# A change to a kernel

A Trainium2 kernel in raw Bass. Each change is traced through the code before it is run; then its result is given, and at the end why.

## The inputs

From the reference program:

~~~python
D_MODEL = 1024
BATCH = 1
SEQ = 2048
DEPTH = 1
HEAD_DIM = 64
ROPE_THETA = 10000.0
RMS_EPS = 1e-6
NEG_INF = -1e30
DIL_PAIRS = ((128, 1), (512, 4), (2048, 16))
DIL_HEADS = 4
DIL_TOTAL_HEADS = len(DIL_PAIRS) * DIL_HEADS
DIL_W = DIL_TOTAL_HEADS * HEAD_DIM
DIL_BLOCK = 64
SWA_Q_HEADS = 8
SWA_KV_HEADS = 2
SWA_WINDOW = 128
SWA_BLOCK = 128
SWA_QW = SWA_Q_HEADS * HEAD_DIM
SWA_KVW = SWA_KV_HEADS * HEAD_DIM
N_BRANCHES = 2
IN_SPLITS = tuple(int(v) for v in np.cumsum([DIL_W, DIL_W, DIL_W, SWA_QW, SWA_KVW, SWA_KVW, D_MODEL]))
IN_WIDTH = 3 * DIL_W + SWA_QW + 2 * SWA_KVW + N_BRANCHES * D_MODEL
MOE_GROUPS = 4
EXPERTS_PER_GROUP = 8
N_EXPERTS = MOE_GROUPS * EXPERTS_PER_GROUP
TOP_K = 2
D_EXPERT = 512
MOE_BLOCK = 128
N_MOD = 6
kernel_name = 'hybrid_dilated_swa_hmoe_adaln_encoder'
_drawn_inputs = setup_inputs
def setup_inputs(seed: int = 0) -> dict:
    key = jax.random.key(seed)
    ks = jax.random.split(key, 20)
    f32 = jnp.float32
    nrm = lambda k, shape, fan: jax.random.normal(k, shape, f32) * (fan ** -0.5)
    L, D = DEPTH, D_MODEL
    return {
        'x': jax.random.normal(ks[0], (BATCH, SEQ, D), f32),
        'c': jax.random.normal(ks[1], (BATCH, D), f32),
        'positions': jnp.broadcast_to(jnp.arange(SEQ, dtype=jnp.int32), (BATCH, SEQ)),
        'w_ada': nrm(ks[2], (L, D, N_MOD * D), D),
        'b_ada': 0.02 * jax.random.normal(ks[3], (L, N_MOD * D), f32),
        'g_mix': 1.0 + 0.05 * jax.random.normal(ks[4], (L, D), f32),
        'w_in': nrm(ks[5], (L, D, IN_WIDTH), D),
        'sink_logits': jax.random.normal(ks[6], (L, SWA_Q_HEADS), f32),
        'w_branch_a': nrm(ks[7], (L, DIL_HEADS * HEAD_DIM, D), DIL_HEADS * HEAD_DIM),
        'w_branch_b': nrm(ks[8], (L, SWA_QW, D), SWA_QW),
        'w_out': nrm(ks[9], (L, D, D), D),
        'g_ffn': 1.0 + 0.05 * jax.random.normal(ks[10], (L, D), f32),
        'w_group': nrm(ks[11], (L, D, MOE_GROUPS), D),
        'b_group': 0.01 * jax.random.normal(ks[12], (L, MOE_GROUPS), f32),
        'w_route': nrm(ks[13], (L, D, N_EXPERTS), D),
        'b_route': 0.01 * jax.random.normal(ks[14], (L, N_EXPERTS), f32),
        'w_expert_gate': nrm(ks[15], (L, N_EXPERTS, D, D_EXPERT), D),
        'w_expert_up': nrm(ks[16], (L, N_EXPERTS, D, D_EXPERT), D),
        'w_expert_down': nrm(ks[17], (L, N_EXPERTS, D_EXPERT, D), D_EXPERT),
        'g_final': 1.0 + 0.05 * jax.random.normal(ks[18], (D,), f32),
    }
def setup_inputs(seed=0):
    import zlib
    import numpy as np
    out = dict(_drawn_inputs(seed))
    spreads = {}
    factors = {'sink_logits': 8.0, 'b_group': 3.189, 'b_route': 3.824}
    for name, (base, spread) in spreads.items():
        noise = np.random.default_rng([zlib.crc32(name.encode()), seed]).standard_normal(out[name].shape)
        drawn = base * np.exp(spread * noise) if base else spread * noise
        out[name] = __import__('jax').numpy.asarray(drawn.astype(out[name].dtype))
    for name, factor in factors.items():
        out[name] = (out[name] * factor).astype(out[name].dtype)
    return out
~~~

## The kernel

This version passes the check below. Parts that the changes do not touch are left out, as marked.

~~~python
import numpy as np
import concourse.bass as bass
from concourse import mybir
from contextlib import ExitStack
F32 = mybir.dt.float32
F32R = mybir.dt.float32r
BF16 = mybir.dt.bfloat16
F16 = mybir.dt.float16
I32 = mybir.dt.int32
ALU = mybir.AluOpType
ACT = mybir.ActivationFunctionType
AX = mybir.AxisListType
ds = bass.ds
P = 128
SEQ = 2048
D = 1024
KD = D // P
TT = SEQ // P
HD = 64
HALF = HD // 2
# ... lines 21 to 23 left out
SCALE = HD ** -0.5
EPS = 1e-6
# ... lines 26 to 28 left out
E = 32
GROUPS = 4
PER_GROUP = E // GROUPS
DE = 512
KE = DE // P
BLK = 128
MAX_BLOCKS = SEQ * 2 // BLK + E
CHUNK = 512
PAD_ROWS = P
ROUND = 4
ROUNDS = SEQ // P // ROUND
FIRST_MOD = 4
LAG = ROUND + 1
# ... lines 42 to 50 stand in the diff
PASSES = 8
# ... lines 52 to 56 left out
STAT = HD + 2
OUT_K = 6
GATE_COLS = KD * 2 * P + OUT_K * P
CHUNKS = SEQ // CHUNK
TILES = CHUNK // P
NJOBS = 6
def wait(eng, sem, n):
    if not (isinstance(n, int) and n <= 0):
        eng.wait_ge(sem, n)
class Chain:
    def __init__(self, eng, sem):
        self.eng, self.sem, self.n = eng, sem, 0
# ... lines 69 to 74 left out
def two_pi_parts():
    rest, parts = 2 * np.pi, []
    for bits in (8, 10, 24):
        scale = 2.0 ** (bits - 1 - np.floor(np.log2(rest)))
# ... lines 79 to 84 left out
def body(nc, A, out, ctx):
# ... lines 86 to 94 left out
    class Plan:
        def __init__(self, at):
            self.at = at
        def __call__(self, name, shape, dt=F32):
            size = int(np.prod(shape[1:])) * {F32: 4, F32R: 4, I32: 4, BF16: 2, F16: 2}[dt]
            t = nc.alloc_sbuf_tensor_at("sb_" + name, shape, dt, offset=self.at)
            self.at += (size + 31) // 32 * 32
            return t
    base = nc.sbuf_base
# ... lines 104 to 110 stand in the diff
    hT = keep("hT", [P, KD, SEQ])
    after_hT = keep.at
# ... lines 113 to 116 left out
    cos_t = top("cos_t", [P, 3 * TT, HALF])
    sin_t = top("sin_t", [P, 3 * TT, HALF])
# ... lines 119 to 125 left out
    ang, turn = sin_t, cos_t
    m2 = Plan(after_hT)
# ... lines 128 to 133 stand in the diff
    kT_dil = m2("kT_dil", [P, SEQ + 2 * HD])
    v_dil = m2("v_dil", [P, TT + 1, P])
    kT_swa_at = m2.at
# ... lines 137 to 150 left out
    late_sum = [m2(f"late_sum{c}", [P, CHUNK]) for c in range(2)]
    late_row = m2("late_row", [1, CHUNK])
    assert m2.at <= top_start, (m2.at, top_start)
    in_swa = Plan(kT_swa_at + P * 4)
    late_bias = in_swa("late_bias", [1, CHUNK])
# ... lines 156 to 172 stand in the diff
    x_hi = [m4(f"x_hi{c}", [P, KD, CHUNK], F32R) for c in range(2)]
# ... lines 174 to 206 left out
    x_in = [m5(f"x_in{c}", [P, D]) for c in range(2)]
# ... lines 208 to 277 left out
    acc = m9("acc", [P, 2 * ROUND, D])
# ... lines 279 to 288 left out
    bank = [ctx.enter_context(nc.psum_tensor(f"bank{i}", [P, 512], F32)) for i in range(3)]
    S_ps = ctx.enter_context(nc.psum_tensor("S_ps", [P, 2, 512], F32))
    E_ps = ctx.enter_context(nc.psum_tensor("E_ps", [P, 2, 512], F32))
    O_ps = ctx.enter_context(nc.psum_tensor("O_ps", [P, 512], F32))
    PS = [bank[0], bank[1], bank[2], S_ps[:, 0, :], S_ps[:, 1, :], E_ps[:, 0, :], E_ps[:, 1, :], O_ps]
    sems = {}
    def sem(name):
        if name not in sems:
            sems[name] = ctx.enter_context(nc.semaphore(name))
        return sems[name]
# ... lines 299 to 301 left out
    block = ctx.enter_context(nc.Block())
# ... lines 303 to 324 left out
    def ring_count(e, j):
        first = 2 if j % RING >= 2 * RING - KD else 1
# ... lines 327 to 332 stand in the diff
        if isinstance(T, int) and T - after >= KD - 1 and (T - after) % KD == KD - 1 and (T - after) // KD < LATE_CHUNKS:
            return (T - after) // KD
        return None
# ... lines 336 to 359 left out
        for T in range(STEPS, STEPS + 3):
# ... lines 361 to 363 left out
    JOBS = ([(0, "b", k) for k in range(4)], [(u, "a", k) for k in range(2) for u in range(2)], [(1, "b", k) for k in range(4)],
# ... lines 365 to 367 left out
    JOB_STEP = 2
# ... lines 369 to 374 left out
    def _(sp):
        xv = A["x"].rearrange("a (t p) n -> p (a t) n", p=P)
        wq = A["w_qkv"].rearrange("n (k p) m -> p n k m", p=P)
# ... lines 378 to 389 stand in the diff
            sp.dma_start(late_w[m % 2][:].rearrange("p (a n) -> p a n", a=1), wv[:, k:k + 1, j * CHUNK:(j + 1) * CHUNK]).then_inc(sem(f"late_in{m % 2}"), 16)
        def late_offsets_in(i):
            wait(sp, sem("late_rows"), i)
            j = FIRST_MOD + i
            sp.dma_start(late_bias[:], A["b_ada"][0:1, j * CHUNK:(j + 1) * CHUNK]).then_inc(sem("g_in"), 16)
            if j // 2 == 4:
                sp.dma_start(late_gain[:], A["g_ffn"][0:1, (j % 2) * CHUNK:(j % 2 + 1) * CHUNK]).then_inc(sem("g_in"), 16)
        def late_out(i):
            sp.wait_ge(sem("late_rows"), i + 1)
            j = FIRST_MOD + i
            sp.dma_start(rows_d[j // 2:j // 2 + 1, (j % 2) * CHUNK:(j % 2 + 1) * CHUNK], late_row[:]).then_inc(sem("rows_out"), 16)
# ... lines 401 to 404 left out
            sp.dma_start(w_raw[c][:].rearrange("p (a b m) -> p a b m", a=1, b=1), wq[:, ds(n // TT, 1), ds(t // 2, 1), c * PIECE:(c + 1) * PIECE]).then_inc(sem(f"w_in{c}"), 16)
# ... lines 406 to 429 stand in the diff
            if late_piece(T) is not None and T + 1 < LATE:
                late_in(T + 1)
            if late_piece(T) is not None and T % KD == KD // 2:
# ... lines 433 to 435 left out
            if g is not None:
                S = T - 3
                s, t = (S // TT) % 2, tile_of(S)
                tok = first_token(g, t)
                for u in units(g):
                    sp.wait_ge(sem("o_done"), unit(g, S, u) + 1)
                    if g < 3:
                        d = dilation(g)
                        dst = o_dil[g:g + 1, ds(tok, P, step=d), ds(s * (2 * STAT), 2 * STAT)]
                        src = o_row[1 - c][u][:].rearrange("p h m -> p (h m)")
                        dst = dst.rearrange("a p m -> (a p) m")
                    else:
                        dst = o_swa[ds(tok, P), ds(s * 256 + u * 128, 128)].rearrange("p (h m) -> p h m", h=2)
                        src = o_row[1 - c][u][:, :, 0:HD]
# ... lines 450 to 534 left out
                sp.wait_ge(sem("gu_lo_ready"), k - RING + 1)
# ... lines 536 to 539 left out
                    sp.wait_ge(sem("gu_lo_ready"), KD * (e + 1) + j - RING + 1)
                elif isinstance(e, int) and e == 0:
                    sp.wait_ge(sem("gu_lo_ready"), KD - RING + j + 1)
                elif j < RING - KE:
                    sp.wait_ge(sem("gu_lo_ready"), KD * e + RING + j + 1)
                else:
                    sp.wait_ge(sem("dn_lo_ready"), KE * e - RING + j + 1)
# ... lines 547 to 554 left out
            sp.wait_ge(sem("dn_lo_ready"), KE * (E - 2) + k + 1)
            dn_piece(E - 1, k, (KD + k) % RING)
        sp.wait_ge(sem("dn_lo_ready"), KE * E)
        for t, row in ((gt2b, rows_d[5:6, :]), (gfb, A["g_final"].rearrange("(a n) -> a n", a=1))):
# ... lines 559 to 593 left out
    @block.gpsimd
# ... lines 595 to 601 stand in the diff
        for k in range(HALF):
            last = nc.gpsimd.memset(invf[:, k:k + 1], float(inv_freq[k]))
# ... lines 604 to 630 left out
        def lower_first(i):
# ... lines 632 to 644 stand in the diff
        for t, lo, hi in ((kT_dil, 0, HD), (kT_dil, HD + SEQ, 2 * HD + SEQ), (kT_swa, 0, P), (kT_swa, P + SEQ, 2 * P + SEQ)):
            ch(nc.gpsimd.memset(t[:, lo:hi], 0.0))
        ch(nc.gpsimd.memset(v_dil[0:HD, 0, :], 0.0))
# ... lines 648 to 720 left out
    def _(act):
        act.wait_ge(sem("c_in"), 16)
        nc.scalar.activation(c_sil[:], c_col[:], ACT.Silu).then_inc(sem("c_silu"), 1)
        def raise_tile(T, c, g):
            tok = first_token(g, tile_of(T))
            nc.scalar.activation(h_hi[c][:], hT[:, :, ds(tok, P, step=dilation(g))], ACT.Copy).then_inc(sem("h_hi_ready"), 1)
        def raise_piece(T, c):
# ... lines 728 to 731 left out
            nc.scalar.activation(w_hi[:, ds(k, 1), c * PIECE:(c + 1) * PIECE], raw, ACT.Copy).then_inc(sem("w_hi_ready"), 1)
# ... lines 733 to 761 stand in the diff
            act.wait_ge(sem("proj_done"), T + 1)
            wait(act, sem("rot_done"), T)
            t = tile_of(T)
            src = bank[c]
# ... lines 766 to 773 left out
        def step(T, c, gs, loads):
# ... lines 775 to 779 left out
            def probs_T(u):
# ... lines 781 to 783 left out
                src = E_ps[:, 0, :] if g3 < 3 else E_ps[:, :, 0:384]
                if g3 < 3:
                    src = src.rearrange("p (h w) -> p h w", h=2)
                nc.scalar.activation(eT[:, :, 0:w], src, ACT.Copy).then_inc(sem("eT_ready"), 1)
            def exponentials(u):
# ... lines 789 to 791 left out
                row = o_row[c][u]
                for h in range(2):
                    last = nc.scalar.activation(e_sb[u][:, h, 0:w], e_sb[u][:, h, 0:w], ACT.Exp, bias=row[:, h, HD:HD + 1],
                                                scale=SCALE, accum_out=row[:, h, HD + 1:HD + 2])
# ... lines 796 to 852 left out
        for q in range(CHUNKS):
            more = q + 1 < CHUNKS
            for n in range(KD):
# ... lines 856 to 869 left out
                    raise_chunk(q + 1, n, (q + 1) % 2)
                act.wait_ge(sem("merged"), N + 1)
                act.dma_start(mT_d[:, n:n + 1, q * CHUNK:(q + 1) * CHUNK], mg[c][:].rearrange("p (a s) -> p a s", a=1)).then_inc(sem(f"mT_out{c}"), 16)
        def high_out(k):
            act.wait_ge(sem(f"slot_in{k % 4}"), 16 * (MOD_LOADS + k // 4 + 1))
            nc.scalar.activation(wo_hi[:, k, :], wo_raw[k % 4][:], ACT.Copy).then_inc(sem("wo_hi_ready"), 1)
        high_out(0)
        def high_tile(t, c, i):
            act.wait_ge(sem(f"m_in{c}"), 16 * (i + 1))
            wait(act, sem("y_done"), t - 1)
            nc.scalar.activation(m_hi[c][:], m_in[c][:], ACT.Copy).then_inc(sem("m_hi_ready"), 1)
        def norm_tile(t, c):
            act.wait_ge(sem("x1_ready"), t + 1)
            nc.scalar.activation(sq2[:], x1[c][:], ACT.Square, accum_out=st2[:, 0:1]).then_inc(sem("sumsq"), 1)
            act.wait_ge(sem("meansq"), ROUNDS + t + 1)
            nc.scalar.activation(st2[:, 2:3], st2[:, 1:2], ACT.Sqrt).then_inc(sem("rms"), 1)
        def evict_tile(t):
            act.wait_ge(sem("h2T_done"), t + 1)
            for j in range(2):
                last = nc.scalar.activation(h2T[:, 4 * j:4 * j + 4, :], PS[4 + j][:].rearrange("p (k s) -> p k s", k=4), ACT.Copy)
# ... lines 890 to 911 left out
            nc.scalar.activation(t[:], t[:], ACT.Exp).then_inc(sem("exponentials"), 1)
# ... lines 913 to 921 stand in the diff
            for k in range(KE):
                slot = (KD + k) % RING
                act.wait_ge(sem(f"ring_in{slot}"), ring_count(e, KD + k) - extra)
                nc.scalar.activation(dn_hi[:, k, :], w_in[slot][:], ACT.Copy).then_inc(sem("dn_hi_ready"), 1)
# ... lines 926 to 932 left out
        def rows_out(g):
            act.wait_ge(sem("down_done"), g + 1)
            act.wait_ge(sem("y_free"), g + 1)
# ... lines 936 to 946 stand in the diff
            nc.scalar.activation(h_hiT[:], PS[6][:].rearrange("p (k s) -> p k s", k=KE), ACT.Copy).then_inc(sem("hT_high"), 1)
# ... lines 948 to 950 left out
        act.sem_inc(sem("y_ready"), 1)
# ... lines 952 to 972 stand in the diff
            act.wait_ge(sem(f"slot_in{r}"), 16 * (MOD_LOADS + OUT_LOADS) + 32 * (q + 1))
            wait(act, sem(f"out_stored{r}"), 16 * q)
            act.sem_inc(sem("last_waits"), 1)
            w0 = pair_w[:, ds(t, 1), 0:1].rearrange("p a b -> p (a b)")
            nc.scalar.activation(acc_row(t), yp[r][:, 0, :], ACT.Copy, scale=w0).then_inc(sem("first_weighed"), 1)
        def roots(q):
            act.wait_ge(sem("meansq"), ROUNDS + TT + q + 1)
            nc.scalar.activation(rms3[:], ms3[:], ACT.Sqrt).then_inc(sem("rms"), 1)
        def last_round(q, more):
            for r in range(ROUND):
# ... lines 983 to 989 left out
                wait(act, sem("sumsq"), 2 * TT + t)
                act.wait_ge(sem("acc_ready"), t + 1)
                act.sem_inc(sem("last_waits"), 1)
                nc.scalar.activation(sq3[:], acc_row(t), ACT.Square, accum_out=ssq3[:, r:r + 1]).then_inc(sem("sumsq"), 1)
# ... lines 994 to 999 left out
    @block.vector
# ... lines 1001 to 1025 stand in the diff
        pf = pos_f[:].rearrange("p (t a) -> p t a", a=1).broadcast_to([P, 3 * TT, HALF])
# ... lines 1027 to 1048 stand in the diff
            row = tile_of(S) + (0 if g == 3 else TT * g)
            nh = 4 if g < 3 else 5
            dve.wait_ge(sem("proj_evicted"), S + 1)
            wait(dve, sem("qkT_done"), S)
# ... lines 1053 to 1062 left out
        def late_add(m):
            i, k = m // KD, m % KD
            dve.wait_ge(sem(f"late_in{m % 2}"), 16 * (m // 2 + 1))
            wait(dve, sem("late_added"), m)
            acc, w, by = late_sum[i % 2][:], late_w[m % 2][:], c_sil[:, k:k + 1]
            if k == 0:
                wait(dve, sem("late_mm"), i - 1)
                ins = nc.vector.tensor_scalar(acc, w, by, None, ALU.mult)
            else:
                ins = nc.vector.scalar_tensor_tensor(acc, w, by, acc, ALU.mult, ALU.add)
            ins.then_inc(sem("late_added"), 1)
        def late_take(i):
            j = FIRST_MOD + i
            dve.wait_ge(sem("late_mm"), i + 1)
            dve.wait_ge(sem("g_in"), 32 + 16 * (i + 1) + 16 * min(max(j - 7, 0), 2))
            wait(dve, sem("rows_out"), 16 * i)
            ins = nc.vector.tensor_tensor(late_row[:], PS[4][0:1, :], late_bias[:], ALU.add)
            if j // 2 == 4:
                link(ins)
                ins = nc.vector.scalar_tensor_tensor(late_row[:], late_row[:], 1.0, late_gain[:], ALU.add, ALU.mult)
            ins.then_inc(sem("late_rows"), 1)
        def step(T, c, gs, loads):
            g1, g2, g3 = gs[2], gs[3], gs[4]
            if g1 is not None:
                S = T - 1
# ... lines 1088 to 1098 left out
                else:
# ... lines 1100 to 1105 stand in the diff
                    n = unit(g2, S, u)
# ... lines 1107 to 1109 left out
                    if g2 < 3:
                        src = S_ps[:, 0, :].rearrange("p (h w) -> p h w", h=2)
                        mk = mask_dil
                    else:
                        src, mk = S_ps[:, :, 0:384], mask_swa
# ... lines 1115 to 1131 left out
                if g3 is not None and u in units(g3):
                    S = T - 3
                    n = unit(g3, S, u)
                    row = o_row[1 - c][u]
                    dve.wait_ge(sem("pv_done"), n + 1)
                    src = O_ps[:, 0:P].rearrange("p (h m) -> p h m", h=2)
                    if g3 < 3:
                        nc.vector.tensor_copy(row[:, :, 0:HD], src).then_inc(sem("o_done"), 1)
                    else:
# ... lines 1141 to 1143 left out
                        nc.vector.reciprocal(rden[:], rden[:]).then_inc(sem("den_step"), 1)
                        dve.wait_ge(sem("den_step"), 2 * (n - SWA_T0) + 2)
                        rb = rden[:].rearrange("p (h a) -> p h a", a=1).broadcast_to([P, 2, HD])
# ... lines 1147 to 1156 stand in the diff
            at = (slice(None), ds(k, 1), ds(q * CHUNK, CHUNK))
            nc.vector.tensor_tensor(hT_lo[at], hT[at], x_hi[cc][:, ds(k, 1), :].bitcast(F32), ALU.subtract).then_inc(sem("x_lo_ready"), 1)
        def merge_link(ins, n):
            ins.then_inc(sem("merge_step"), 1)
            dve.wait_ge(sem("merge_step"), n)
        def merge_tile(j):
            n = 8 * j
            rows = od[j % 2][:].rearrange("p g (h m) -> p g h m", m=STAT)
# ... lines 1165 to 1183 left out
        def lower_rows(q):
            for b in range(3):
                dve.wait_ge(sem("o_hi_ready"), 3 * q + b + 1)
                at = (slice(None), slice(2 * b, 2 * b + 2), slice(None))
# ... lines 1188 to 1223 left out
            dve.wait_ge(sem("sumsq"), 1 * TT + t + 1)
            nc.vector.tensor_scalar(st2[:, 1:2], st2[:, 0:1], 1.0 / D, EPS, ALU.mult, ALU.add).then_inc(sem("meansq"), 1)
            dve.wait_ge(sem("rms"), ROUNDS + t + 1)
            nc.vector.reciprocal(st2[:, 3:4], st2[:, 2:3]).then_inc(sem("rstd"), 1)
            dve.wait_ge(sem("rstd"), ROUNDS + t + 1)
# ... lines 1229 to 1318 left out
        dve.sem_inc(sem("tables_ready"), 1)
        def gate_up_low(e, k, slot, count):
# ... lines 1321 to 1328 stand in the diff
                dve.wait_ge(sem("dn_hi_ready"), KE * e + k + 1)
                nc.vector.tensor_tensor(dn_lo[:, k, :], w_in[(KD + k) % RING][:], dn_hi[:, k, :].bitcast(F32), ALU.subtract).then_inc(sem("dn_lo_ready"), 1)
        def rows_low(g):
            dve.wait_ge(sem("xT_high"), g + 1)
# ... lines 1333 to 1342 stand in the diff
            gate_up_low(0, k, (k + 2 * RING - KD) % RING, k + 1)
# ... lines 1344 to 1361 stand in the diff
            steps_done = [0]
            def link3(ins):
                steps_done[0] += 1
                ins.then_inc(sem("last_step"), 1)
                dve.wait_ge(sem("last_step"), 2 * t + steps_done[0])
            w1 = pair_w[:, ds(t, 1), 1:2].rearrange("p a b -> p (a b)")
            row = acc_row(t)
# ... lines 1369 to 1373 left out
            dve.wait_ge(sem("sumsq"), 2 * TT + ROUND * (q + 1))
            nc.vector.tensor_scalar(ms3[:], ssq3[:], 1.0 / D, EPS, ALU.mult, ALU.add).then_inc(sem("meansq"), 1)
        def inverse_roots(q):
            dve.wait_ge(sem("rms"), ROUNDS + TT + q + 1)
            nc.vector.reciprocal(rstd3[:], rms3[:]).then_inc(sem("rstd"), 1)
            dve.wait_ge(sem("rstd"), ROUNDS + TT + q + 1)
# ... lines 1380 to 1403 left out
    @block.tensor
# ... lines 1405 to 1434 stand in the diff
                for a, (x, w) in enumerate(((h_hi, w_hi), (h_hi, w_lo), (h_lo, w_hi))):
                    last = nc.tensor.matmul(bank[c][:, 0:PASS_COLS].rearrange("p (a m) -> p a m", a=1), x[c][:, k, :], w[:, ds(row + k, 1), :], start=(k == 0 and a == 0), stop=(k == KD - 1 and a == 2))
            if ks[-1] == KD - 1:
                last.then_inc(sem("proj_done"), 1)
        def step(T, c, gs, loads):
            g, g1, g2, g3 = gs[1], gs[2], gs[3], gs[4]
            if g is not None:
                pe.wait_ge(sem("h_lo_ready"), T + 1)
                pe.wait_ge(sem("w_lo_ready"), TT * (T // TT) + TT)
                wait(pe, sem("proj_evicted"), T - 1)
                project(T, c, g, (0, 1, 2, 3))
            if late_due(T, 2) is not None:
# ... lines 1447 to 1453 stand in the diff
                if g1 < 3:
                    nc.tensor.transpose(tb[:, 0:P], qk_rot[:, 0:P], ident[:])
                    last = nc.tensor.transpose(tb[:, P:2 * P], qk_rot[:, P:2 * P], ident[:])
# ... lines 1457 to 1464 left out
            for u in (0, 1):
# ... lines 1466 to 1473 left out
                if g2 is not None and u in units(g2):
                    S = T - 2
# ... lines 1476 to 1493 left out
                if g3 is not None and u in units(g3):
                    S = T - 3
# ... lines 1496 to 1619 left out
        def turn_rows(g):
            pe.wait_ge(sem("xg_in"), 16 * (g + 1))
            wait(pe, sem("xT_ready"), g)
            for k in range(KD):
                last = nc.tensor.transpose(PS[2 + k // 4][:, (k % 4) * P:(k % 4 + 1) * P], xg[:, k * P:(k + 1) * P], ident[:])
# ... lines 1625 to 1633 stand in the diff
                                                start=(k == 0 and a == 0), stop=(k == KD - 1 and a == 2))
# ... lines 1635 to 1643 stand in the diff
                                                start=(k == 0 and a == 0), stop=(k == KE - 1 and a == 2))
# ... lines 1645 to 1657 left out
        with pe.Fori(1, total - 1) as g:
            turn_rows(g + 1)
            e_was = expert(g - 1)
# ... lines 1661 to 1669 left out
def kernel(**inputs):
# ... lines 1671 to 1679 left out
    def columns(*runs):
# ... lines 1681 to 1695 left out
    for n, v in laid.items():
        arrays[f"in_{n}"] = v = _np.ascontiguousarray(v)
        A[n] = nc.dram_tensor(f"in_{n}", v.shape, _mybir.dt.from_np(v.dtype), kind="ExternalInput").ap()
# ... lines 1699 to 1702 left out
~~~

## The check

Each version is built for the chip and then run in the instruction-level simulator with its race detector on. The run must end, and the outputs must be finite and agree with the reference within bounds. A version can fail by a data race, a semaphore race, a deadlock, NaN or inf, wrong values, a read of memory that it has not written, or a refusal by the build. The simulator fills memory that was never written with NaN and refuses most reads of bytes that still belong to an earlier tile.

## Change 1, to the kernel above

~~~diff
--- before.py
+++ after.py
@@ -42,9 +42,13 @@
 RING = 6
 PIECES = KD + KE
 assert PIECES == 2 * RING
+EARLY, LATER = range(KD // 2), range(KD // 2, KD)
 MOD_CHUNKS = N_MOD * D // CHUNK
 MOD_HALVES = 2 * FIRST_MOD
-MOD_LOADS = MOD_HALVES // 4
+WADA = 3
+MOD_LOADS = 0
+XBUF = 3
+POOL_ROWS = ((1, 3), (1, 3), (1, 3), (3,))
 LATE_CHUNKS = MOD_CHUNKS - FIRST_MOD
 LATE = LATE_CHUNKS * KD
 OUT_LOADS = KD // 4
@@ -104,7 +108,8 @@
     base = (base + 31) // 32 * 32
     keep = Plan(base)
     ident = keep("ident", [P, P])
-    ones_col = keep("ones_col", [P, 1])
+    columns = keep("columns", [P, 3])
+    ones_col, eps_col, half_pi = (columns[:, i:i + 1] for i in range(3))
     c_sil = keep("c_sil", [P, KD])
     A1 = keep("A1", [P, KD])
     B1 = keep("B1", [P, KD])
@@ -128,6 +133,7 @@
     w_raw = [m2(f"w_raw{c}", [P, PIECE]) for c in range(2)]
     w_hi = m2("w_hi", [P, 2 * KD, PASS_COLS], F32R)
     first_pass_end = m2.at + KD * PASS_COLS * 4
+    w_lo_at = m2.at
     w_lo = m2("w_lo", [P, 2 * KD, PASS_COLS], F32R)
     h_hi = [m2(f"h_hi{c}", [P, KD, P], F32R) for c in range(2)]
     h_lo = [m2(f"h_lo{c}", [P, KD, P], F32R) for c in range(2)]
@@ -156,17 +162,18 @@
     late_gain = in_swa("late_gain", [1, CHUNK])
     m0 = Plan(first_pass_end)
     w_first = m0("w_first", [P, KD, PASS_COLS])
+    wada = [m0(f"wada{r}", [P, KD // 2, CHUNK]) for r in range(WADA)]
     c_col = m0("c_col", [P, KD])
     bias_col = m0("bias_col", [P, 2 * KD])
     gain_col = m0("gain_col", [P, KD])
-    wada = [m0(f"wada{r}", [P, KD // 2, CHUNK]) for r in range(4)]
-    x_round = [m0(f"x_round{c}", [P, ROUND, D]) for c in range(2)]
-    xn = [m0(f"xn{c}", [P, D]) for c in range(2)]
-    sq1 = m0("sq1", [P, D])
-    ssq1 = m0("ssq1", [P, ROUND])
-    ms1 = m0("ms1", [P, ROUND])
-    rms1 = m0("rms1", [P, ROUND])
-    rstd1 = m0("rstd1", [P, ROUND])
+    x_round = [m0(f"x_round{c}", [P, ROUND, D]) for c in range(XBUF)]
+    ssq1 = m0("ssq1", [P, TT])
+    rms1 = m0("rms1", [P, TT])
+    rstd1 = m0("rstd1", [P, TT])
+    in_lo = Plan(w_lo_at)
+    sq1 = in_lo("sq1", [P, D])
+    mod_sum = [in_lo(f"mod_sum{c}", [P, CHUNK]) for c in range(2)]
+    assert in_lo.at <= first_pass_end
     assert m0.at <= top_start, (m0.at, top_start)
     m4 = Plan(after_hT)
     hT_lo = Plan(after_hT - KD * SEQ * 4)("hT_lo", [P, KD, SEQ], F32R)
@@ -327,6 +334,9 @@
         return 16 * (first + 2 * e + j // RING + 1)
     def group_of(T):
         return min(max(T, 0) // TILES_PER_GROUP, 3)
+    TURN_BANKS = 7
+    def turn_bank(n):
+        return PS[(0, 1, 3, 4, 5, 6, 7)[n % TURN_BANKS]][:]
     def late_piece(T):
         return T if isinstance(T, int) and 0 <= T < LATE else None
     def late_due(T, after):
@@ -378,12 +388,11 @@
         wv = A["w_ada"].rearrange("a (k p) n -> p (a k) n", p=P)
         def ada_half(n):
             j, h = n // 2, n % 2
-            wait(sp, sem("mod_mm"), n - 3)
-            sp.dma_start(wada[n % 4][:], wv[:, h * (KD // 2):(h + 1) * (KD // 2), j * CHUNK:(j + 1) * CHUNK]).then_inc(sem(f"slot_in{n % 4}"), 16)
+            wait(sp, sem("mod_added"), (KD // 2) * (n - WADA + 1))
+            sp.dma_start(wada[n % WADA][:], wv[:, h * (KD // 2):(h + 1) * (KD // 2), j * CHUNK:(j + 1) * CHUNK]).then_inc(sem(f"slot_in{n % WADA}"), 16)
         def x_in_round(q):
-            for r in range(2):
-                wait(sp, sem(f"xn_ready{r}"), ROUND // 2 * (q - 1))
-            sp.dma_start(x_round[q % 2][:], xv[:, ROUND * q:ROUND * (q + 1), :]).then_inc(sem(f"x_in{q % 2}"), 16)
+            wait(sp, sem("xT_done"), KD * (q - XBUF + 1))
+            sp.dma_start(x_round[q % XBUF][:], xv[:, ROUND * q:ROUND * (q + 1), :]).then_inc(sem(f"x_in{q % 2}"), 16)
         def late_in(m):
             wait(sp, sem("late_added"), m - 1)
             j, k = FIRST_MOD + m // KD, m % KD
@@ -406,24 +415,25 @@
         sp.dma_start(c_col[:], A["c"].rearrange("a (k p) -> p (a k)", p=P), allow_slow_non_contiguous=True).then_inc(sem("c_in"), 16)
         sp.dma_start(bias_col[:], A["b_ada"][0:1, 0:2 * D].rearrange("a (j p) -> p (a j)", p=P), allow_slow_non_contiguous=True).then_inc(sem("g_in"), 16)
         sp.dma_start(gain_col[:], A["g_mix"][0:1, :].rearrange("a (j p) -> p (a j)", p=P), allow_slow_non_contiguous=True).then_inc(sem("g_in"), 16)
-        x_in_round(0)
         pos = A["positions"]
         sp.dma_start(pos_i[:, 0:TT], pos.rearrange("a (t i) -> i (a t)", i=P), allow_slow_non_contiguous=True).then_inc(sem("pos_in"), 16)
         for r in range(4):
             sp.dma_start(pos_i[:, TT + 4 * r:TT + 4 * r + 4], pos.rearrange("a (b i r) -> r i (a b)", i=P, r=4)[r], allow_slow_non_contiguous=True).then_inc(sem("pos_in"), 16)
         sp.dma_start(pos_i[:, 2 * TT:3 * TT], pos.rearrange("a (i r) -> i (a r)", i=P)).then_inc(sem("pos_in"), 16)
         sp.dma_start(sink_bc[:], A["sink_logits"][0:1, :].broadcast_to([P, SWA_HEADS])).then_inc(sem("pos_in"), 16)
+        x_in_round(0)
+        x_in_round(1)
         for n in range(MOD_HALVES):
             ada_half(n)
-        x_in_round(1)
+        x_in_round(2)
+        x_in_round(3)
         for h in range(2):
             rows = slice(h * (KD // 2), (h + 1) * (KD // 2))
             sp.dma_start(w_first[:, rows, :].rearrange("p (a k) m -> p a k m", a=1), wq[:, 0:1, rows, :]).then_inc(sem(f"w_in{h}"), 16)
         for n in range(TT, TT + 2):
             piece(n, n % 2)
-        x_in_round(2)
-        x_in_round(3)
         sp.wait_ge(sem("h_all"), TT)
+        sp.wait_ge(sem("h_all_act"), TT)
         late_in(0)
         def step(T, c, gs, loads):
             g = gs[4]
@@ -595,7 +605,9 @@
     def _(pool):
         ch = Chain(pool, sem("pool_chain"))
         ch(nc.gpsimd.memset(ident[:], 0.0))
-        ch(nc.gpsimd.memset(ones_col[:], 1.0))
+        ch(nc.gpsimd.memset(ones_col, 1.0))
+        ch(nc.gpsimd.memset(eps_col, EPS))
+        ch(nc.gpsimd.memset(half_pi, float(np.pi / 2)))
         ch.join()
         nc.gpsimd.affine_select(out=ident[:], in_=ident[:], compare_op=ALU.not_equal, fill=1.0, base=0,
                                 pattern=[[-1, P]], channel_multiplier=1).then_inc(sem("ident_ready"), 1)
@@ -632,13 +644,23 @@
             pool.wait_ge(sem("w_hi_ready"), 4 * (i + 1))
             rows = slice(2 * i, 2 * i + 2)
             nc.gpsimd.tensor_tensor(w_lo[:, rows, :], w_first[:, rows, :], w_hi[:, rows, :].bitcast(F32), ALU.subtract).then_inc(sem("w_lo_ready"), 4)
-        for t in range(1, TT, 2):
-            pool.wait_ge(sem("rstd"), t // ROUND + 1)
-            wait(pool, sem("xT_done"), t - 1)
-            nc.gpsimd.tensor_scalar(xn[1][:], x_round[t // ROUND % 2][:, t % ROUND, :], rstd1[:, t % ROUND:t % ROUND + 1], None, ALU.mult).then_inc(sem("xn_ready1"), 1)
-            if t >= TT // 2:
-                lower_first((t - TT // 2) // 2)
+        def scale_rows(q):
+            pool.wait_ge(sem("rstd"), q + 1)
+            for r in POOL_ROWS[q]:
+                row = x_round[q % XBUF][:, r, :]
+                nc.gpsimd.tensor_scalar(row, row, rstd1[:, ROUND * q + r:ROUND * q + r + 1], None, ALU.mult).then_inc(sem("xn_pool"), 1)
+        scale_rows(0)
+        pool.wait_ge(sem("turned"), 1)
+        lim = 3.1415925
+        nc.gpsimd.tensor_scalar(ang[:], ang[:], lim, -lim, ALU.min, ALU.max).then_inc(sem("reduced"), 1)
+        for q in range(1, ROUNDS):
+            scale_rows(q)
+        pool.wait_ge(sem("sumsq"), TT)
+        pool.wait_ge(sem("mod_mm"), FIRST_MOD)
+        for i in range(KD // 2):
+            lower_first(i)
         pool.wait_ge(sem("h_all"), TT)
+        pool.wait_ge(sem("h_all_act"), TT)
         lower_tile(0, 0, 0)
         for q in qst:
             ch(nc.gpsimd.memset(q[:], 0.0))
@@ -733,29 +755,49 @@
         def squares(q):
             act.wait_ge(sem(f"x_in{q % 2}"), 16 * (q // 2 + 1))
             for r in range(ROUND):
-                wait(act, sem("sumsq"), ROUND * q + r)
-                nc.scalar.activation(sq1[:], x_round[q % 2][:, r, :], ACT.Square, accum_out=ssq1[:, r:r + 1]).then_inc(sem("sumsq"), 1)
-            act.wait_ge(sem("meansq"), q + 1)
-            nc.scalar.activation(rms1[:], ms1[:], ACT.Sqrt).then_inc(sem("rms"), 1)
-        def scale_row(t):
-            act.wait_ge(sem("rstd"), t // ROUND + 1)
-            wait(act, sem("xT_done"), t - 1)
-            nc.scalar.activation(xn[0][:], x_round[t // ROUND % 2][:, t % ROUND, :], ACT.Copy, scale=rstd1[:, t % ROUND:t % ROUND + 1]).then_inc(sem("xn_ready0"), 1)
+                t = ROUND * q + r
+                wait(act, sem("sumsq"), t)
+                nc.scalar.activation(sq1[:], x_round[q % XBUF][:, r, :], ACT.Square, accum_out=ssq1[:, t:t + 1]).then_inc(sem("sumsq"), 1)
+            act.wait_ge(sem("sumsq"), ROUND * (q + 1))
+            at = slice(ROUND * q, ROUND * (q + 1))
+            nc.scalar.activation(rms1[:, at], ssq1[:, at], ACT.Sqrt, bias=eps_col, scale=1.0 / D).then_inc(sem("rms"), 1)
+        def scale_rows(q):
+            act.wait_ge(sem("rstd"), q + 1)
+            for r in range(ROUND):
+                if r not in POOL_ROWS[q]:
+                    row = x_round[q % XBUF][:, r, :]
+                    nc.scalar.activation(row, row, ACT.Copy, scale=rstd1[:, ROUND * q + r:ROUND * q + r + 1]).then_inc(sem("xn_act"), 1)
+        def take_blocks(q):
+            act.wait_ge(sem("columns"), 1)
+            for k in range(1, KD, 2):
+                act.wait_ge(sem("xT_done"), KD * q + k + 1)
+                nc.scalar.activation(hT[:, k, q * CHUNK:(q + 1) * CHUNK], turn_bank(KD * q + k), ACT.Identity, bias=B1[:, k:k + 1], scale=A1[:, k:k + 1]).then_inc(sem("h_all_act"), 1)
         def raise_first(i):
             act.wait_ge(sem(f"w_in{i // 2}"), 16)
             rows = slice(2 * i, 2 * i + 2)
             nc.scalar.activation(w_hi[:, rows, :], w_first[:, rows, :], ACT.Copy).then_inc(sem("w_hi_ready"), 4)
-        for q in range(ROUNDS):
-            squares(q)
-            if q == 1:
-                act.wait_ge(sem("reduced"), 2)
-                nc.scalar.activation(sin_t[:], ang[:], ACT.Sin).then_inc(sem("angles_ready"), 1)
-                nc.scalar.activation(cos_t[:], turn[:], ACT.Sin).then_inc(sem("angles_ready"), 1)
-            for r in range(0, ROUND, 2):
-                scale_row(ROUND * q + r)
-                if q >= 2:
-                    raise_first(2 * (q - 2) + r // 2)
+        act.wait_ge(sem("ident_ready"), 1)
+        squares(0)
+        scale_rows(0)
+        squares(1)
+        scale_rows(1)
+        act.wait_ge(sem("reduced"), 1)
+        nc.scalar.activation(turn[:], ang[:], ACT.Abs).then_inc(sem("reduced"), 1)
+        act.wait_ge(sem("reduced"), 2)
+        nc.scalar.activation(sin_t[:], ang[:], ACT.Sin).then_inc(sem("angles_ready"), 1)
+        nc.scalar.activation(cos_t[:], turn[:], ACT.Sin, bias=half_pi, scale=-1.0).then_inc(sem("angles_ready"), 1)
+        take_blocks(0)
+        squares(2)
+        scale_rows(2)
+        take_blocks(1)
+        squares(3)
+        scale_rows(3)
+        take_blocks(2)
+        for i in range(KD // 2):
+            raise_first(i)
+        take_blocks(3)
         act.wait_ge(sem("h_all"), TT)
+        act.wait_ge(sem("h_all_act"), TT)
         raise_tile(0, 0, 0)
         act.wait_ge(sem("attn_consts"), 1)
         def take_projection(T, c, g):
@@ -913,9 +955,9 @@
         def gate_up_high(e, k, slot, count):
             act.wait_ge(sem(f"ring_in{slot}"), count)
             nc.scalar.activation(gu[:, ds(gu_row(e, 0, k), 1), :], w_in[slot][:].rearrange("p (a n) -> p a n", a=1), ACT.Copy).then_inc(sem("gu_hi_ready"), 1)
-        def next_expert_high(g, e):
+        def next_expert_high(g, e, pieces):
             wait(act, sem("gu_done"), g)
-            for j in range(KD):
+            for j in pieces:
                 gate_up_high(e + 1, j, j % RING, ring_count(e, j))
         def down_high(g, e, extra=0):
             wait(act, sem("down_done"), g)
@@ -936,11 +978,12 @@
             for j in range(2):
                 last = nc.scalar.activation(y_sb[:, j * 512:(j + 1) * 512], PS[4 + j][:], ACT.Copy)
             last.then_inc(sem("y_ready"), 1)
-        def block(g):
+        def block_head(g):
             act.wait_ge(sem("gu_done"), g + 1)
             wait(act, sem("hT_done"), g)
             nc.scalar.activation(hg[:], PS[0][:], ACT.Silu).then_inc(sem("silu_done"), 1)
             rows_T(g + 1)
+        def block_tail(g):
             if not isinstance(g, int):
                 rows_out(g - 1)
             act.wait_ge(sem("hT_done"), g + 1)
@@ -952,21 +995,27 @@
         act.wait_ge(sem("tables_ready"), 1)
         total = act.value_load(ends[0:1, E - 1:E], min_val=E, max_val=MAX_BLOCKS)
         rows_T(0)
-        next_expert_high(0, 0)
-        block(0)
+        block_head(0)
+        next_expert_high(0, 0, range(KD))
+        block_tail(0)
         down_high(0, 0)
         with act.Fori(1, total) as g:
             e = act.value_load(expert_of[0:1, ds(g, 1)], min_val=0, max_val=E - 1)
             e_was = act.value_load(expert_of[0:1, ds(g - 1, 1)], min_val=0, max_val=E - 1)
             with act.If(e_was < e):
                 with act.If(e < E - 1):
-                    next_expert_high(g, e)
-            block(g)
-            with act.If(e_was < e):
-                with act.If(e < E - 1):
+                    next_expert_high(g, e, EARLY)
+                    block_head(g)
+                    next_expert_high(g, e, LATER)
+                    block_tail(g)
                     down_high(g, e)
                 with act.Else():
+                    block_head(g)
+                    block_tail(g)
                     down_high(g, e, 16)
+            with act.Else():
+                block_head(g)
+                block_tail(g)
         rows_out(total - 1)
         def weigh(q, r):
             t = ROUND * q + r
@@ -1001,25 +1050,34 @@
     def _(dve):
         ch = Chain(dve, sem("dve_chain"))
         link = lambda ins: (ch(ins), ch.join())
+        def add_chunk(j):
+            for k in range(KD):
+                n, m = 2 * j + k // (KD // 2), KD * j + k
+                if k % (KD // 2) == 0:
+                    dve.wait_ge(sem(f"slot_in{n % WADA}"), 16 * (n // WADA + 1))
+                wait(dve, sem("mod_added"), m)
+                acc, w, by = mod_sum[j % 2][:], wada[n % WADA][:, k % (KD // 2), :], c_sil[:, k:k + 1]
+                if k == 0:
+                    wait(dve, sem("mod_mm"), j - 1)
+                    ins = nc.vector.tensor_scalar(acc, w, by, None, ALU.mult)
+                else:
+                    ins = nc.vector.scalar_tensor_tensor(acc, w, by, acc, ALU.mult, ALU.add)
+                ins.then_inc(sem("mod_added"), 1)
         def take_columns():
-            dve.wait_ge(sem("mod_mm"), MOD_HALVES)
+            dve.wait_ge(sem("mod_mm"), FIRST_MOD)
             dve.wait_ge(sem("g_in"), 32)
             link(nc.vector.tensor_tensor(B1[:], bank[2][:, 0:KD], bias_col[:, 0:KD], ALU.add))
             link(nc.vector.tensor_tensor(A1[:], bank[2][:, KD:2 * KD], bias_col[:, KD:2 * KD], ALU.add))
             link(nc.vector.scalar_tensor_tensor(A1[:], A1[:], 1.0, gain_col[:], ALU.add, ALU.mult))
+            dve.sem_inc(sem("columns"), 1)
         def row_stats(q):
-            dve.wait_ge(sem("sumsq"), ROUND * (q + 1))
-            nc.vector.tensor_scalar(ms1[:], ssq1[:], 1.0 / D, EPS, ALU.mult, ALU.add).then_inc(sem("meansq"), 1)
             dve.wait_ge(sem("rms"), q + 1)
-            for r in range(2):
-                wait(dve, sem(f"xn_ready{r}"), ROUND // 2 * q)
-            nc.vector.reciprocal(rstd1[:], rms1[:]).then_inc(sem("rstd"), 1)
-        def take_tile(t):
-            dve.wait_ge(sem("xT_done"), t + 1)
-            for k in range(KD):
-                src = PS[3 + 2 * (t % 2) + k // 4][:, (k % 4) * P:(k % 4 + 1) * P]
-                last = nc.vector.tensor_scalar(hT[:, k, t * P:(t + 1) * P], src, A1[:, k:k + 1], B1[:, k:k + 1], ALU.mult, ALU.add)
-            last.then_inc(sem("h_all"), 1)
+            at = slice(ROUND * q, ROUND * (q + 1))
+            nc.vector.reciprocal(rstd1[:, at], rms1[:, at]).then_inc(sem("rstd"), 1)
+        def take_blocks(q):
+            for k in range(0, KD, 2):
+                dve.wait_ge(sem("xT_done"), KD * q + k + 1)
+                nc.vector.tensor_scalar(hT[:, k, q * CHUNK:(q + 1) * CHUNK], turn_bank(KD * q + k), A1[:, k:k + 1], B1[:, k:k + 1], ALU.mult, ALU.add).then_inc(sem("h_all"), 1)
         dve.wait_ge(sem("pos_in"), 112)
         dve.wait_ge(sem("invf_ready"), 1)
         link(nc.vector.tensor_copy(pos_f[:], pos_i[:]))
@@ -1027,22 +1085,24 @@
         fr = invf[:].rearrange("p (a f) -> p a f", a=1).broadcast_to([P, 3 * TT, HALF])
         link(nc.vector.tensor_tensor(ang[:], pf, fr, ALU.mult))
         link(nc.vector.tensor_scalar(turn[:], ang[:], float(1 / (2 * np.pi)), MAGIC, ALU.mult, ALU.add))
-        row_stats(0)
         link(nc.vector.tensor_scalar(turn[:], turn[:], -MAGIC, None, ALU.add))
         for part in PI2:
             link(nc.vector.scalar_tensor_tensor(ang[:], turn[:], -part, ang[:], ALU.mult, ALU.add))
-        lim = 3.1415925
-        nc.vector.tensor_scalar(ang[:], ang[:], lim, -lim, ALU.min, ALU.max).then_inc(sem("reduced"), 1)
-        dve.wait_ge(sem("reduced"), 1)
-        link(nc.vector.scalar_tensor_tensor(turn[:], ang[:], -1.0, ang[:], ALU.mult, ALU.max))
-        nc.vector.tensor_scalar(turn[:], turn[:], -1.0, float(np.pi / 2), ALU.mult, ALU.add).then_inc(sem("reduced"), 1)
+        dve.sem_inc(sem("turned"), 1)
         link(nc.vector.tensor_scalar(nsink[:], sink_bc[:], -1.0, None, ALU.mult))
+        row_stats(0)
+        dve.wait_ge(sem("c_silu"), 1)
+        add_chunk(0)
         row_stats(1)
+        for j in range(1, FIRST_MOD):
+            add_chunk(j)
         take_columns()
-        for t in range(TT):
-            take_tile(t)
-            if t % ROUND == ROUND - 1 and t // ROUND + 2 < ROUNDS:
-                row_stats(t // ROUND + 2)
+        take_blocks(0)
+        take_blocks(1)
+        row_stats(2)
+        take_blocks(2)
+        row_stats(3)
+        take_blocks(3)
         dve.wait_ge(sem("attn_consts"), 1)
         dve.wait_ge(sem("angles_ready"), 2)
         def rotary(S, g):
@@ -1100,6 +1160,10 @@
                     nc.vector.tensor_copy(kT_swa[0:HD, ds(P + t * P, P)], tb[0:HD, 2 * P:3 * P])
                     last = nc.vector.tensor_copy(kT_swa[HD:P, ds(P + t * P, P)], tb[0:HD, 2 * P:3 * P])
                 last.then_inc(sem("qk_ready"), 1)
+            if late_piece(T) is not None:
+                late_add(T)
+            if late_due(T, 3) is not None:
+                late_take(late_due(T, 3))
             for u in (0, 1):
                 if g2 is not None and u in units(g2):
                     S = T - 2
@@ -1147,10 +1211,6 @@
                         nc.vector.tensor_tensor(row[:, :, 0:HD], src, rb, ALU.mult).then_inc(sem("o_done"), 1)
             if gs[1] == 3 and g2 != 3:
                 rotary(T, 3)
-            if late_piece(T) is not None:
-                late_add(T)
-            if late_due(T, 3) is not None:
-                late_take(late_due(T, 3))
         schedule(dve, step)
         def lower_chunk(q, k, cc):
             dve.wait_ge(sem("x_hi_ready"), KD * q + k + 1)
@@ -1321,8 +1381,8 @@
             dve.wait_ge(sem("gu_hi_ready"), count)
             raw = w_in[slot][:].rearrange("p (a n) -> p a n", a=1)
             nc.vector.tensor_tensor(gu[:, ds(gu_row(e, 1, k), 1), :], raw, gu[:, ds(gu_row(e, 0, k), 1), :].bitcast(F32), ALU.subtract).then_inc(sem("gu_lo_ready"), 1)
-        def next_expert_low(e):
-            for j in range(KD):
+        def next_expert_low(e, pieces):
+            for j in pieces:
                 gate_up_low(e + 1, j, j % RING, KD * (e + 1) + j + 1)
         def down_low(e):
             for k in range(KE):
@@ -1333,10 +1393,11 @@
             for j in range(2):
                 last = nc.vector.tensor_tensor(x_loT[:, 4 * j:4 * j + 4, :], PS[2 + j][:].rearrange("p (k s) -> p k s", k=4), x_hiT[:, 4 * j:4 * j + 4, :].bitcast(F32), ALU.subtract)
             last.then_inc(sem("xT_ready"), 1)
-        def block(g):
+        def block_head(g):
             dve.wait_ge(sem("silu_done"), g + 1)
             nc.vector.tensor_tensor(hg[:], hg[:], PS[1][:], ALU.mult).then_inc(sem("h_ready"), 1)
             rows_low(g + 1)
+        def block_tail(g):
             dve.wait_ge(sem("hT_high"), g + 1)
             nc.vector.tensor_tensor(h_loT[:], PS[6][:].rearrange("p (k s) -> p k s", k=KE), h_hiT[:].bitcast(F32), ALU.subtract).then_inc(sem("hT_ready"), 1)
         for k in range(KD):
@@ -1344,18 +1405,25 @@
         dve.wait_ge(sem("tables_ready"), 1)
         total = dve.value_load(ends[0:1, E - 1:E], min_val=E, max_val=MAX_BLOCKS)
         rows_low(0)
-        next_expert_low(0)
-        block(0)
+        block_head(0)
+        next_expert_low(0, range(KD))
+        block_tail(0)
         down_low(0)
         with dve.Fori(1, total) as g:
             e = dve.value_load(expert_of[0:1, ds(g, 1)], min_val=0, max_val=E - 1)
             e_was = dve.value_load(expert_of[0:1, ds(g - 1, 1)], min_val=0, max_val=E - 1)
             with dve.If(e_was < e):
                 with dve.If(e < E - 1):
-                    next_expert_low(e)
-            block(g)
-            with dve.If(e_was < e):
+                    next_expert_low(e, EARLY)
+                    block_head(g)
+                    next_expert_low(e, LATER)
+                with dve.Else():
+                    block_head(g)
+                block_tail(g)
                 down_low(e)
+            with dve.Else():
+                block_head(g)
+                block_tail(g)
         dve.wait_ge(sem("rows_in"), 112)
         def total_row(q, r):
             t = ROUND * q + r
@@ -1405,30 +1473,30 @@
     def _(pe):
         pe.wait_ge(sem("ident_ready"), 1)
         pe.wait_ge(sem("c_silu"), 1)
-        def mod_chunk(j):
-            for h in range(2):
-                n = 2 * j + h
-                pe.wait_ge(sem(f"slot_in{n % 4}"), 16 * (n // 4 + 1))
+        def mod_columns(j):
+            pe.wait_ge(sem("mod_added"), KD * (j + 1))
             for c in range(CHUNK // P):
-                col = bank[2][:, 4 * j + c:4 * j + c + 1]
-                for k in range(KD):
-                    w = wada[(2 * j + k // (KD // 2)) % 4][:, k % (KD // 2), c * P:(c + 1) * P]
-                    last = nc.tensor.matmul(col, w, c_sil[:, k:k + 1], start=(k == 0), stop=(k == KD - 1))
-            last.then_inc(sem("mod_mm"), 2)
-        def turn_first(t):
-            pe.wait_ge(sem(f"xn_ready{t % 2}"), t // 2 + 1)
-            wait(pe, sem("h_all"), t - 1)
-            for k in range(KD):
-                last = nc.tensor.transpose(PS[3 + 2 * (t % 2) + k // 4][:, (k % 4) * P:(k % 4 + 1) * P], xn[t % 2][:, k * P:(k + 1) * P], ident[:])
-            last.then_inc(sem("xT_done"), 1)
-        for j in range(FIRST_MOD):
-            mod_chunk(j)
-            if j == 1:
-                turn_first(0)
-                turn_first(1)
-        for t in range(2, TT):
-            turn_first(t)
+                last = nc.tensor.matmul(bank[2][:, 4 * j + c:4 * j + c + 1], mod_sum[j % 2][:, c * P:(c + 1) * P], ones_col, start=True, stop=True)
+            last.then_inc(sem("mod_mm"), 1)
+        def turn_blocks(q, ks):
+            pe.wait_ge(sem("xn_pool"), sum(len(rows) for rows in POOL_ROWS[:q + 1]))
+            pe.wait_ge(sem("xn_act"), sum(ROUND - len(rows) for rows in POOL_ROWS[:q + 1]))
+            for k in ks:
+                n = KD * q + k
+                if n >= TURN_BANKS:
+                    pe.wait_ge(sem("h_all_act" if (n - TURN_BANKS) % 2 else "h_all"), (n - TURN_BANKS) // 2 + 1)
+                for r in range(ROUND):
+                    last = nc.tensor.transpose(turn_bank(n)[:, r * P:(r + 1) * P], x_round[q % XBUF][:, r, k * P:(k + 1) * P], ident[:])
+                last.then_inc(sem("xT_done"), 1)
+        mod_columns(0)
+        turn_blocks(0, range(TURN_BANKS))
+        for j in range(1, FIRST_MOD):
+            mod_columns(j)
+        turn_blocks(0, range(TURN_BANKS, KD))
+        for q in range(1, ROUNDS):
+            turn_blocks(q, range(KD))
         pe.wait_ge(sem("h_all"), TT)
+        pe.wait_ge(sem("h_all_act"), TT)
         def project(T, c, g, ks):
             row = ((T // TT) % 2) * KD
             for k in ks:
@@ -1447,7 +1515,7 @@
                 i = late_due(T, 2)
                 pe.wait_ge(sem("late_added"), KD * (i + 1))
                 wait(pe, sem("late_rows"), i)
-                nc.tensor.matmul(PS[4][0:1, :], ones_col[:], late_sum[i % 2][:], start=True, stop=True).then_inc(sem("late_mm"), 1)
+                nc.tensor.matmul(PS[4][0:1, :], ones_col, late_sum[i % 2][:], start=True, stop=True).then_inc(sem("late_mm"), 1)
             if g1 is not None:
                 pe.wait_ge(sem("rot_done"), T)
                 tb = bank[2]
@@ -1625,9 +1693,9 @@
             last.then_inc(sem("xgT_done"), 1)
         def gate_up(g, e):
             pe.wait_ge(sem("xT_ready"), g + 1)
-            pe.wait_ge(sem("gu_lo_ready"), KD * (e + 1))
             wait(pe, sem("h_ready"), g)
             for k in range(KD):
+                pe.wait_ge(sem("gu_lo_ready"), KD * e + k + 1)
                 for j in range(2):
                     for a, (x, part) in enumerate(((x_hiT, 0), (x_hiT, 1), (x_loT, 0))):
                         last = nc.tensor.matmul(PS[j][:].rearrange("p (a n) -> p a n", a=1), x[:, k, :], gu[:, ds(gu_row(e, part, k), 1), j * DE:(j + 1) * DE],
@@ -1635,9 +1703,9 @@
             last.then_inc(sem("gu_done"), 1)
         def down(g, e):
             pe.wait_ge(sem("hT_ready"), g + 1)
-            pe.wait_ge(sem("dn_lo_ready"), KE * (e + 1))
             pe.wait_ge(sem("y_ready"), g + 1)
             for k in range(KE):
+                pe.wait_ge(sem("dn_lo_ready"), KE * e + k + 1)
                 for j in range(2):
                     for a, (x, w) in enumerate(((h_hiT, dn_hi), (h_hiT, dn_lo), (h_loT, dn_hi))):
                         last = nc.tensor.matmul(PS[4 + j][:], x[:, k, :], w[:, k, j * 512:(j + 1) * 512],
~~~

### Trace

1. The diff, in order.
 - Constants: EARLY/LATER, WADA = 3, MOD_LOADS from MOD_HALVES//4 to 0, XBUF = 3, POOL_ROWS.
 - `columns` holds ones_col, eps_col and half_pi.
 - Layout: w_lo_at, `in_lo` with sq1 and mod_sum in the first half of w_lo; 3 wada slots, 3 x_round slots; xn and ms1 dropped.
 - turn_bank: PS 0,1,3..7.
 - SP: ada_half on `slot_in{n % WADA}`, x_in_round on xT_done, new issue order, h_all_act wait.
 - Pool: column memsets, scale_rows, clamp of ang, late lower_first.
 - ACT: squares, in-place scaling, take_blocks for odd k, Abs/Sin.
 - MoE on ACT and DVE: block split into head and tail, next expert pieces split.
 - DVE: add_chunk, row_stats, take_blocks, late_add/late_take moved earlier.
 - PE: mod_columns, turn_blocks, per-k waits in gate_up and down.

2. Space. Large m0 tiles before: 4 wada of 8192 B, 2 x_round of 16384 B, 2 xn and sq1 of 4096 B, 77824 B. After: 3*8192 + 3*16384 = 73728 B. The area shrinks. `in_lo` takes 4096 + 2*2048 = 8192 B, guarded by an assert. The w_lo writer, lower_first, waits `sumsq` TT (all sq1 writes) and `mod_mm` FIRST_MOD (all reads of mod_sum). This aliasing closes.

3. New columns. Pool memsets them and joins before affine_select posts ident_ready; ACT waits ident_ready before squares(0), and PE waits it too. They are written before the first read.

4. x_round. Can rounds 0 and 2, both on x_in0, be in flight together? Round 2 waits for nothing of its own, since KD*(2-3+1) = 0. SP issues it after ada_half(3), which waits mod_added >= 4. DVE reaches add_chunk(0) only after row_stats(0), hence rms 1, hence ACT's wait x_in0 >= 16. Round 0 has landed. Round 3 overwrites slot 0 after xT_done 8; PE reaches block 7 only after mod_columns(1), whose adds follow row_stats(1) and so x_in1 >= 16. Both reuses are ordered.

5. wada slots. Halves 0..7 go to slots 0,1,2,0,1,2,0,1. Half 3 waits mod_added 4, half 7 waits 20 = the end of half 4, the previous user of slot 1. DVE waits 16*(n//3+1): half 6 asks 48 on slot_in0. Correct inside this phase. The final totals are slot_in0 = 48, slot_in1 = 48, slot_in2 = 32, slot_in3 = 0.

6. PSUM turning. Blocks 0..6 fill seven banks, bank 2 staying with the modulation columns. Block n >= 7 waits for block n-7: n = 7 waits h_all 1, n = 8 waits h_all_act 1, n = 16 waits h_all_act 5, n = 31 (n-7 = 24) waits h_all 13. KD is even, so the parity split between DVE (even) and ACT (odd) matches the ordinals. Each engine gives 4 per round, 16 = TT in all. Bank reuse is ordered.

7. Does that phase hang? DVE take_columns needs mod_mm 4; PE does columns 1..3 before block 7. ACT take_blocks(0) needs `columns` and xT_done 8, both reachable, and rms 2 was posted before it. scale_rows(2) needs rstd 3, posted by DVE after take_blocks(1), which needs PE through block 14 and so h_all_act 4 at most, given by take_blocks(0). Block 16 waits h_all_act 5, which comes from ACT's take_blocks(1) using block 9. No cycle.

8. Angles. DVE posts `turned` after its links; Pool clamps ang, `reduced` 1; ACT writes turn, `reduced` 2, then both Sin. cos(x) = sin(pi/2 - |x|), matched by scale -1.0 and bias half_pi. Closed.

9. RMS. Sqrt of ssq/D + EPS through the bias equals the former meansq path. But meansq counts are read later: `act.wait_ge(sem("meansq"), ROUNDS + t + 1)` in norm_tile. The old row_stats gave ROUNDS increments and the new one none. Printed posts afterwards: one per tile in the st2 line, and later one per round in the ms3 line. For t = 0 ACT waits 5, while DVE has posted 1 and then waits `rms` ROUNDS + 0 + 1 = 5, which ACT would post after meansq. rms had 4 from the first phase.

10. That is followed further. Tile 0: ACT posts sumsq, DVE posts meansq = 1, ACT waits for 5, DVE waits for rms 5. Tiles 1..4 cannot supply the missing four, as DVE is stuck behind tile 0's rms. Could a left-out line raise meansq by four? The printed hunks remove the only first-phase post, `nc.vector.tensor_scalar(ms1[:]...).then_inc(sem("meansq"), 1)`, and the wait is untouched; in the passing code ROUNDS + t + 1 equalled that four plus the tile posts exactly. An extra hidden post would have made the old counts wrong. This is a certain stall in norm_tile(0).

11. MOD_LOADS. Before norm_tile, ACT's `high_out(0)` waits slot_in0 >= 16*(0 + 0 + 1) = 16. By step 5 slot_in0 already holds 48 from wada loads. So the wait no longer observes the load of wo_raw[0]. Old code: two loads per slot, MOD_LOADS = 2, wait 48. With slot_in3 = 0 only slot 3 is still right. Do other waits order that DMA before ACT's read? None of ACT's waits up to this Copy counts an increment of that load or of a later one; earlier increments cannot show that its data landed. The Copy into wo_hi[:, 0, :] and the DMA write of wo_raw[0] are unordered. k = 1, 2, 4, 5, 6 are alike.

12. late_add and late_take move before the u loop. late_mm was issued one step earlier, and late_take still waits late_mm, g_in and rows_out; it only frees PS[4] sooner. Closed.

13. MoE. EARLY pieces, block_head, LATER pieces occur in the same order on ACT and DVE. block_head(g) needs gate_up(g), whose pieces were made ready one expert earlier; the per-k waits count KD*e + k + 1 up to the old KD*(e+1). For e = E-1 both engines skip the pieces and keep down. WAR stays on gu_done g. No cycle is seen.

14. Weighing. Two count faults stand: slot_in with MOD_LOADS = 0 against real totals 48/48/32/0, and meansq short by ROUNDS. The first is met earlier in program order: high_out(0) stands before the norm tiles on ACT, and its read has no ordering against the load on any schedule. The race detector should stop there; the stall at norm_tile(0) would follow otherwise. The forecast is a data race on wo_raw, with deadlock the main alternative.

Verdict before the run: it fails with a data race (chance of passing: 4 in 100).

### Result

The version failed with a semaphore race.

~~~text
SemaphoreRace: Activation (I-2464) waits for semaphore $110 w_in0 >= 16, which can be met by SP (I-287) (incremented it to 16) and also by SP (I-289) (incremented it to 32): on hardware the wait may pass after either.
~~~

## Trying a fix

ACT's I-2464, the wait w_in0 >= 16 in `raise_first`, counts SP's I-287, the w_first half; SP's I-289, `piece(TT, 0)`, raises the same semaphore to 32. Nothing printed orders I-289 after either the wait or I-287. Before, `x_in_round(2)` was issued behind the pieces, and ACT waited for it first; moving it ahead of w_first likely removed that order. Across engines, increments of both loads can mix to 16. A repair must order each piece after the load: SP waits w_in0, w_in1 >= 16, which keeps the new issue order. Two count slips are mended too. Step 11: slot_in holds wada loads that MOD_LOADS = 0 ignores, so wada gets its own semaphores. Steps 9 and 10: row_stats lost four meansq posts, restored here.

~~~diff
--- before.py
+++ after.py
@@ -390,5 +390,5 @@
             j, h = n // 2, n % 2
             wait(sp, sem("mod_added"), (KD // 2) * (n - WADA + 1))
-            sp.dma_start(wada[n % WADA][:], wv[:, h * (KD // 2):(h + 1) * (KD // 2), j * CHUNK:(j + 1) * CHUNK]).then_inc(sem(f"slot_in{n % WADA}"), 16)
+            sp.dma_start(wada[n % WADA][:], wv[:, h * (KD // 2):(h + 1) * (KD // 2), j * CHUNK:(j + 1) * CHUNK]).then_inc(sem(f"mod_in{n % WADA}"), 16)
         def x_in_round(q):
             wait(sp, sem("xT_done"), KD * (q - XBUF + 1))
@@ -432,4 +432,5 @@
             sp.dma_start(w_first[:, rows, :].rearrange("p (a k) m -> p a k m", a=1), wq[:, 0:1, rows, :]).then_inc(sem(f"w_in{h}"), 16)
         for n in range(TT, TT + 2):
+            sp.wait_ge(sem(f"w_in{n % 2}"), 16)
             piece(n, n % 2)
         sp.wait_ge(sem("h_all"), TT)
@@ -1055,5 +1056,5 @@
                 n, m = 2 * j + k // (KD // 2), KD * j + k
                 if k % (KD // 2) == 0:
-                    dve.wait_ge(sem(f"slot_in{n % WADA}"), 16 * (n // WADA + 1))
+                    dve.wait_ge(sem(f"mod_in{n % WADA}"), 16 * (n // WADA + 1))
                 wait(dve, sem("mod_added"), m)
                 acc, w, by = mod_sum[j % 2][:], wada[n % WADA][:, k % (KD // 2), :], c_sil[:, k:k + 1]
@@ -1073,4 +1074,5 @@
         def row_stats(q):
             dve.wait_ge(sem("rms"), q + 1)
+            dve.sem_inc(sem("meansq"), 1)
             at = slice(ROUND * q, ROUND * (q + 1))
             nc.vector.reciprocal(rstd1[:, at], rms1[:, at]).then_inc(sem("rstd"), 1)
~~~

Each piece is now issued after SP has seen the full 16 of its w_first half, so its increment follows those that ACT counts. SP has already issued every x round by then, so the wait closes no cycle. slot_in starts at 0 again for wo_raw, matching MOD_LOADS = 0, and meansq again holds ROUNDS before norm_tile. Three more semaphores are needed. The remaining risk is a left-out count or an order that the removed loads once gave; passing is more likely than not. Chance of passing: 70 in 100.

The patched version passed the check.

The run confirms the patch as a whole; no run tested the `mod_in` or `meansq` hunks alone, and the patched version was not run on a chip. It cures the fault: each piece now follows its half's landed load. It gives up issuing each of the first two pieces before the `w_first` half on its semaphore has landed, and apart from the two count repairs it keeps the rest of the change. The try's "must" is too strong: ordering each piece after ACT's wait, or giving `w_first` semaphores of its own, would also meet the rule, and issuing `x_in_round(2)` behind the pieces again may do as well.

## Why change 1 failed

For a wait for at least a count, an increment that it did not count is safe when it is ordered after the wait, or after the increments that the wait counted. The opening lines of `piece` are left out; the message, not the printed code, shows that they gave neither order.

Before the change, ACT's `squares(2)` likely gave the protection. The Trainium skill on DMA says that a semaphore increment lands after every earlier write of its engine. If these loads use all 16 engines, the full count of the later x round shows that both earlier loads had posted.

On a chip, ACT could copy rows of `w_first` that have not arrived, which is real harm (not run).

The trace in hindsight. No step visited `w_in0`. Step 1 filed the SP hunk as "new issue order", and step 7 checked that phase only for hangs. That the x rounds had moved ahead of the pieces, and that the new `h_all_act` wait stood below them, was not weighed.

Step 14 expected the detector to stop with a data race at the `slot_in` read. The run reported a semaphore race at `raise_first`, which precedes `high_out(0)` on ACT.

Steps 9 to 11 found further faults by sound arithmetic. Step 11 left out `weigh`, whose wait uses the same constant. The failing run reported none of these. The patched version has neither fault: the `wada` loads count on `mod_in`, and `row_stats` posts `meansq` once a round.

In step 13, "the same order" holds between ACT and DVE only; against the old code, `block_head` moved ahead of the LATER pieces.

To carry over. When a change reorders loads or the waits around them, list for each wait the increments of its semaphore that it does not count and that earlier waits have not already shown the waiting engine, and require that each be ordered after that wait or after the increments that the wait counts. Issuing the next load only once the earlier count has fully landed is one way to get that order.
